# Rotary embedding in the sliding-window branch: the half-swap moves from a TensorE matmul to SBUF-to-SBUF DMAs on the Pool queue

A Trainium2 kernel in raw Bass, reviewed for correctness before it was run.

## The reference

~~~python
import math
import jax
import jax.numpy as jnp
from jax import lax
import numpy as np
D_MODEL = 1024
BATCH = 1
SEQ = 512
DEPTH = 2
CHUNK = 64
NORM_EPS = 1e-6
L2_EPS = 1e-6
D_FF = 2816
MACARON_WEIGHT = 0.5
DN_HEADS = 4
DN_HEAD_DIM = 128
DN_WIDTH = DN_HEADS * DN_HEAD_DIM
CONV_K = 4
SWA_Q_HEADS = 8
SWA_KV_HEADS = 2
SWA_GROUP = SWA_Q_HEADS // SWA_KV_HEADS
SWA_HEAD_DIM = 64
SWA_Q_WIDTH = SWA_Q_HEADS * SWA_HEAD_DIM
SWA_KV_WIDTH = SWA_KV_HEADS * SWA_HEAD_DIM
SWA_WINDOW = 128
WINDOW_CHUNKS = SWA_WINDOW // CHUNK
ROPE_THETA = 10000.0
MIX_SPLIT_SIZES = (DN_WIDTH, DN_WIDTH, DN_WIDTH, DN_WIDTH, DN_HEADS, DN_HEADS,
                   SWA_Q_WIDTH, SWA_KV_WIDTH, SWA_KV_WIDTH, D_MODEL, D_MODEL)
MIX_IN_WIDTH = sum(MIX_SPLIT_SIZES)
kernel_name = "hybrid_gdn_swa_macaron_block"
def rms_norm(x, gain):
    xf = x.astype(jnp.float32)
    y = xf * lax.rsqrt(jnp.mean(xf * xf, axis=-1, keepdims=True) + NORM_EPS)
    return (y * gain.astype(jnp.float32)).astype(x.dtype)
def l2_norm(x):
    return x * lax.rsqrt(jnp.sum(x * x, axis=-1, keepdims=True) + L2_EPS)
def swiglu(u, w_in, w_out):
    gate, up = jnp.split(u @ w_in, 2, axis=-1)
    return (jax.nn.silu(gate) * up) @ w_out
def causal_depthwise_conv(x, w):
    k = w.shape[0]
    s = x.shape[1]
    xp = jnp.pad(x, ((0, 0), (k - 1, 0), (0, 0)))
    return sum(xp[:, j:j + s] * w[j] for j in range(k))
def apply_rope(t, cos, sin):
    half = t.shape[-1] // 2
    tf = t.astype(jnp.float32)
    t1, t2 = tf[..., :half], tf[..., half:]
    c = cos[None, :, None, :]
    s_ = sin[None, :, None, :]
    return jnp.concatenate([t1 * c - t2 * s_, t2 * c + t1 * s_], axis=-1)
def to_chunks(t, n):
    b = t.shape[0]
    return jnp.moveaxis(t.reshape((b, n, CHUNK) + t.shape[2:]), 3, 2)
def gated_delta_rule(q, k, v, g, beta):
    b, s, h, dk = q.shape
    dv = v.shape[-1]
    n = s // CHUNK
    qc = to_chunks(q * dk ** -0.5, n)
    kc = to_chunks(k, n)
    vc = to_chunks(v, n)
    gc = jnp.cumsum(to_chunks(g, n), axis=-1)
    bc = to_chunks(beta, n)
    idx = jnp.arange(CHUNK)
    causal = idx[:, None] >= idx[None, :]
    strict = idx[:, None] > idx[None, :]
    decay = jnp.exp(jnp.where(causal, gc[..., :, None] - gc[..., None, :], -jnp.inf))
    k_beta = kc * bc[..., None]
    v_beta = vc * bc[..., None]
    lower = jnp.where(strict, jnp.einsum('bnhid,bnhjd->bnhij', k_beta, kc) * decay, 0.0)
    a_mat = jnp.eye(CHUNK, dtype=jnp.float32) + lower
    rhs = jnp.concatenate([v_beta, k_beta * jnp.exp(gc)[..., None]], axis=-1)
    sol = lax.linalg.triangular_solve(a_mat, rhs, left_side=True, lower=True, unit_diagonal=True)
    u_c, w_c = sol[..., :dv], sol[..., dv:]
    attn_qk = jnp.einsum('bnhid,bnhjd->bnhij', qc, kc) * decay
    def step(state, inp):
        q_i, k_i, u_i, w_i, g_i, a_i = inp
        v_new = u_i - jnp.einsum('bhcd,bhde->bhce', w_i, state)
        o = (jnp.einsum('bhcd,bhde->bhce', q_i * jnp.exp(g_i)[..., None], state)
             + jnp.einsum('bhij,bhje->bhie', a_i, v_new))
        g_last = g_i[..., -1]
        state = (state * jnp.exp(g_last)[..., None, None]
                 + jnp.einsum('bhcd,bhce->bhde', k_i * jnp.exp(g_last[..., None] - g_i)[..., None], v_new))
        return state, o
    xs = tuple(jnp.moveaxis(t, 1, 0) for t in (qc, kc, u_c, w_c, gc, attn_qk))
    _, o = lax.scan(step, jnp.zeros((b, h, dk, dv), jnp.float32), xs)
    o = jnp.moveaxis(jnp.moveaxis(o, 0, 1), 2, 3)
    return o.reshape(b, s, h, dv)
def deltanet_branch(q, k, v, z, beta_logit, alpha_logit, conv_w, a_log, dt_bias, out_norm):
    b, s, _ = q.shape
    qkv = jax.nn.silu(causal_depthwise_conv(jnp.concatenate([q, k, v], axis=-1), conv_w))
    qkv = qkv.astype(jnp.float32).reshape(b, s, 3, DN_HEADS, DN_HEAD_DIM)
    qh = l2_norm(qkv[:, :, 0])
    kh = l2_norm(qkv[:, :, 1])
    vh = qkv[:, :, 2]
    beta = jax.nn.sigmoid(beta_logit.astype(jnp.float32))
    g = -jnp.exp(a_log.astype(jnp.float32)) * jax.nn.softplus(
        alpha_logit.astype(jnp.float32) + dt_bias.astype(jnp.float32))
    o = gated_delta_rule(qh, kh, vh, g, beta)
    zh = z.astype(jnp.float32).reshape(b, s, DN_HEADS, DN_HEAD_DIM)
    o = rms_norm(o, out_norm) * jax.nn.silu(zh)
    return o.reshape(b, s, DN_WIDTH)
def swa_sink_branch(q, k, v, sinks, cos, sin):
    b, s, _ = q.shape
    n = s // CHUNK
    qh = apply_rope(q.reshape(b, s, SWA_Q_HEADS, SWA_HEAD_DIM), cos, sin)
    kh = apply_rope(k.reshape(b, s, SWA_KV_HEADS, SWA_HEAD_DIM), cos, sin)
    vh = v.astype(jnp.float32).reshape(b, s, SWA_KV_HEADS, SWA_HEAD_DIM)
    pad = (WINDOW_CHUNKS - 1) * CHUNK
    kp = jnp.pad(kh, ((0, 0), (pad, 0), (0, 0), (0, 0)))
    vp = jnp.pad(vh, ((0, 0), (pad, 0), (0, 0), (0, 0)))
    kb = jnp.concatenate([kp[:, j * CHUNK:j * CHUNK + s].reshape(b, n, CHUNK, SWA_KV_HEADS, SWA_HEAD_DIM)
                          for j in range(WINDOW_CHUNKS)], axis=2)
    vb = jnp.concatenate([vp[:, j * CHUNK:j * CHUNK + s].reshape(b, n, CHUNK, SWA_KV_HEADS, SWA_HEAD_DIM)
                          for j in range(WINDOW_CHUNKS)], axis=2)
    qb = qh.reshape(b, n, CHUNK, SWA_KV_HEADS, SWA_GROUP, SWA_HEAD_DIM)
    scores = jnp.einsum('bnqkgd,bnjkd->bnkgqj', qb, kb) * SWA_HEAD_DIM ** -0.5
    chunk_ids = jnp.arange(n)[:, None] - (WINDOW_CHUNKS - 1) + jnp.arange(WINDOW_CHUNKS)[None, :]
    key_valid = jnp.repeat(chunk_ids >= 0, CHUNK, axis=1)
    scores = jnp.where(key_valid[None, :, None, None, None, :], scores, -jnp.inf)
    sink = sinks.astype(jnp.float32).reshape(SWA_KV_HEADS, SWA_GROUP)[None, None, :, :, None, None]
    m = jnp.maximum(jnp.max(scores, axis=-1, keepdims=True), sink)
    p = jnp.exp(scores - m)
    probs = p / (jnp.sum(p, axis=-1, keepdims=True) + jnp.exp(sink - m))
    out = jnp.einsum('bnkgqj,bnjkd->bnqkgd', probs, vb)
    return out.reshape(b, s, SWA_Q_WIDTH)
def setup_inputs(seed: int = 0) -> dict:
    key = jax.random.key(seed)
    ks = jax.random.split(key, 24)
    f32 = jnp.float32
    def dense(k, fan_in, fan_out):
        return jax.random.normal(k, (DEPTH, fan_in, fan_out), f32) * fan_in ** -0.5
    def gain(k, n):
        return 1.0 + 0.02 * jax.random.normal(k, (DEPTH, n), f32)
    dt = jnp.exp(jax.random.uniform(ks[10], (DEPTH, DN_HEADS), f32, math.log(1e-3), math.log(1e-1)))
    return {
        "x": jax.random.normal(ks[0], (BATCH, SEQ, D_MODEL), f32),
        "ffn1_pre_norm": gain(ks[1], D_MODEL),
        "ffn1_w_in": dense(ks[2], D_MODEL, 2 * D_FF),
        "ffn1_w_out": dense(ks[3], D_FF, D_MODEL),
        "ffn1_post_norm": gain(ks[4], D_MODEL),
        "mix_pre_norm": gain(ks[5], D_MODEL),
        "mix_w_in": dense(ks[6], D_MODEL, MIX_IN_WIDTH),
        "dn_conv_w": jax.random.normal(ks[7], (DEPTH, CONV_K, 3 * DN_WIDTH), f32) * CONV_K ** -0.5,
        "dn_a_log": jnp.log(jax.random.uniform(ks[8], (DEPTH, DN_HEADS), f32, 1.0, 16.0)),
        "dn_dt_bias": dt + jnp.log(-jnp.expm1(-dt)),
        "dn_out_norm": gain(ks[9], DN_HEAD_DIM),
        "swa_sinks": jax.random.normal(ks[11], (DEPTH, SWA_Q_HEADS), f32),
        "w_branch_a": dense(ks[12], DN_WIDTH, D_MODEL),
        "w_branch_b": dense(ks[13], SWA_Q_WIDTH, D_MODEL),
        "mix_w_out": dense(ks[14], D_MODEL, D_MODEL),
        "mix_post_norm": gain(ks[15], D_MODEL),
        "ffn2_pre_norm": gain(ks[16], D_MODEL),
        "ffn2_w_in": dense(ks[17], D_MODEL, 2 * D_FF),
        "ffn2_w_out": dense(ks[18], D_FF, D_MODEL),
        "ffn2_post_norm": gain(ks[19], D_MODEL),
    }
def reference(x, ffn1_pre_norm, ffn1_w_in, ffn1_w_out, ffn1_post_norm, mix_pre_norm, mix_w_in,
              dn_conv_w, dn_a_log, dn_dt_bias, dn_out_norm, swa_sinks, w_branch_a, w_branch_b,
              mix_w_out, mix_post_norm, ffn2_pre_norm, ffn2_w_in, ffn2_w_out, ffn2_post_norm):
    s = x.shape[1]
    half = SWA_HEAD_DIM // 2
    inv_freq = ROPE_THETA ** (-jnp.arange(half, dtype=jnp.float32) / half)
    ang = jnp.arange(s, dtype=jnp.float32)[:, None] * inv_freq[None, :]
    cos, sin = jnp.cos(ang), jnp.sin(ang)
    split_points = [int(p) for p in np.cumsum(MIX_SPLIT_SIZES)[:-1]]
    for l in range(DEPTH):
        x = x + MACARON_WEIGHT * rms_norm(
            swiglu(rms_norm(x, ffn1_pre_norm[l]), ffn1_w_in[l], ffn1_w_out[l]), ffn1_post_norm[l])
        u = rms_norm(x, mix_pre_norm[l])
        (dq, dk, dv, dz, db, da, sq, sk, sv, gate_a, gate_b) = jnp.split(u @ mix_w_in[l], split_points, axis=-1)
        y_a = deltanet_branch(dq, dk, dv, dz, db, da, dn_conv_w[l], dn_a_log[l], dn_dt_bias[l],
                              dn_out_norm[l]).astype(x.dtype)
        y_b = swa_sink_branch(sq, sk, sv, swa_sinks[l], cos, sin).astype(x.dtype)
        merged = (jax.nn.sigmoid(gate_a) * (y_a @ w_branch_a[l])
                  + jax.nn.sigmoid(gate_b) * (y_b @ w_branch_b[l]))
        x = x + rms_norm(merged @ mix_w_out[l], mix_post_norm[l])
        x = x + MACARON_WEIGHT * rms_norm(
            swiglu(rms_norm(x, ffn2_pre_norm[l]), ffn2_w_in[l], ffn2_w_out[l]), ffn2_post_norm[l])
    return x
_drawn_inputs = setup_inputs
def setup_inputs(seed=0):
    import zlib
    import numpy as np
    out = dict(_drawn_inputs(seed))
    spreads = {}
    factors = {'ffn1_post_norm': 2.955,
     'dn_out_norm': 8.839,
     'swa_sinks': 8.0,
     'ffn2_pre_norm': 4.145,
     'ffn2_post_norm': 16.281,
     'mix_post_norm': 3.0}
    for name, (base, spread) in spreads.items():
        noise = np.random.default_rng([zlib.crc32(name.encode()), seed]).standard_normal(out[name].shape)
        drawn = base * np.exp(spread * noise) if base else spread * noise
        out[name] = jnp.asarray(drawn.astype(out[name].dtype))
    for name, factor in factors.items():
        out[name] = (out[name] * factor).astype(out[name].dtype)
    return out
~~~

## The kernel before

This version passed the check below.

Parts that the change does not touch are left out, as marked.

~~~python
import concourse.bass as bass
from concourse import mybir
from contextlib import ExitStack
DEPTH, SEQ, D, FF = 2, 512, 1024, 2816
P = 128
KT = D // P
FT = FF // P
TT = SEQ // P
CH = 64
NCH = SEQ // CH
H = 4
EPS = 1e-6
DK_SCALE = float(P) ** -0.5
SWA_SCALE = float(CH) ** -0.5
RING = 4
RAWS = 2
A_CHUNKS = (FT // 2) * (KT // 2)
B_CHUNKS = 24
M_CHUNKS = 56
LAYER_CHUNKS = 2 * (A_CHUNKS + B_CHUNKS) + M_CHUNKS
CHUNK_A = (0, A_CHUNKS + B_CHUNKS + M_CHUNKS)
CHUNK_M = A_CHUNKS + B_CHUNKS
M_UNITS = 36 * 4 + 4 * 2 + 16 * 4
LAYER_UNITS = 2 * 4 * (A_CHUNKS + B_CHUNKS) + M_UNITS
UNIT_A = (0, 4 * (A_CHUNKS + B_CHUNKS) + M_UNITS)
UNIT_M = 4 * (A_CHUNKS + B_CHUNKS)
M_TILES = 38 + 16 + 8
FFN_TILES = 2 * FT + KT
LAYER_TILES = 2 * FFN_TILES + M_TILES
TILE_A = (0, FFN_TILES + M_TILES)
TILE_M = FFN_TILES
HALVES = range(16, 20)
def ends(L, n):
    return L == DEPTH - 1 and n == 2
def out_ks(i):
    return (i,) if i < 2 else (2 * i - 2, 2 * i - 1)
def m_unit(j):
    return UNIT_M + (4 * j if j < 16 else 64 + 2 * (j - 16) if j < 20 else 72 + 4 * (j - 20))
G_PRE, G_POST = (0, 16), (8, 24)
G_MIXPRE, G_MIXPOST = 32, 40
C_CONV = 48
C_ONORM = 96
C_ALOG, C_DT, C_SINK = 97, 101, 105
C_BA = 109
NPAR = C_BA + 64
K_ID, K_ONE, K_TRI, K_STRICT, K_ROT = (P * i for i in range(5))
K_S64 = 5 * P
K_I64, K_TRI64, K_M01 = K_S64, K_S64 + 64, K_S64 + 128
K_I8 = K_S64 + 192
K_LEV = K_I8 + 8
LEVELS = 6
NCONST = K_LEV + 64 * LEVELS
def mix_steps():
    s = {j: [] for j in range(M_CHUNKS)}
    s[3] = [("xnorm",), ("evac", 0), ("evac", 1), ("evac", 2), ("ba",), ("evac", 3), ("conv", 0)]
    s[4] = [("bat",), ("gprep",), ("silu", 0), ("conv", 1)]
    s[5] = [("gsum",), ("conv", 2), ("silu", 1)]
    s[6] = [("conv", 3), ("silu", 2), ("decay", 0), ("decay", 1)]
    s[7] = [("evac", 4), ("evac", 5), ("evac", 6), ("evac", 7), ("silu", 3), ("off", 0), ("off", 1), ("conv", 4)]
    s[8] = [("ktr", 0), ("ktr", 1), ("conv", 5), ("silu", 4)]
    s[9] = [("ktr", 2), ("ktr", 3), ("knorm",), ("conv", 6), ("silu", 5)]
    s[10] = [("conv", 7), ("silu", 6), ("kk", 0), ("kk", 1)]
    s[11] = [("evac", 8), ("evac", 9), ("evac", 10), ("evac", 11), ("silu", 7), ("kk", 2), ("kk", 3), ("conv", 8)]
    s[12] = [("conv", 9), ("silu", 8), ("inv1", 0), ("inv1", 1)]
    s[13] = [("conv", 10), ("silu", 9), ("lst", 0), ("invp", 0, 1), ("invp", 1, 1)]
    s[14] = [("conv", 11), ("silu", 10), ("lst", 1), ("invd", 0, 1), ("invd", 1, 1)]
    s[15] = [("evac", 12), ("evac", 13), ("evac", 14), ("evac", 15), ("silu", 11), ("lst", 2),
             ("invp", 0, 2), ("invp", 1, 2)]
    s[16] = [("lst", 3), ("lq",), ("rope", 0), ("rope", 1), ("invd", 0, 2), ("invd", 1, 2)]
    s[17] = [("rope", 2), ("rope", 3), ("invp", 0, 3), ("invp", 1, 3), ("vtr", 0), ("vtr", 1), ("amask",)]
    s[18] = [("qk", 0), ("qk", 1), ("invd", 0, 3), ("invd", 1, 3), ("vtr", 2)]
    s[19] = [("evac", 16), ("evac", 17), ("qk", 2), ("qk", 3), ("invp", 0, 4), ("invp", 1, 4), ("vtr", 3), ("rope", 4)]
    s[20] = [("invd", 0, 4), ("invd", 1, 4), ("vwin", 0), ("vwin", 1)]
    s[21] = [("invp", 0, 5), ("invp", 1, 5)]
# ... lines 75 to 102 left out
MIX_STEPS = mix_steps()
def banks_of(step):
# ... lines 105 to 107 left out
    if k == "lst":
        return (5,) if x == 0 else ()
    if k in ("decay", "vx"):
        return (6 + x,)
    if k == "off":
        return (4 + x,)
    if k == "ktr":
        return ((6, 7, 4, 6)[x],)
    if k == "kk":
        return ((7, 4, 6, 7)[x],)
    if k == "qk":
        return (2 + x % 2,)
    if k == "inv1":
        return (6 + x,)
    if k in ("invp", "zx"):
        return (4,) if x == 0 else (6,)
    if k == "invd":
        return (7, 4) if x == 0 else (6, 7)
    if k == "rope":
        return (2 + x % 2,) if x < 4 else (5,)
    if k == "wt":
        return (7,) if x % 2 == 0 else (4,)
    if k == "pt":
        return (6,)
    if k == "pv":
        return (7,)
    if k in ("sv", "otr"):
        return (4,)
    if k == "so":
        return ((7,) if x else ()) + (6,) + ((4,) if x < TT - 1 else ())
    return ()
def count_uses():
    seen, use = {b: 0 for b in (2, 3, 4, 5, 6, 7)}, {}
    for j in range(M_CHUNKS):
        for step in MIX_STEPS[j]:
            for b in banks_of(step):
                use[step, b] = seen[b]
                seen[b] += 1
    for h in range(1, 4):
        use[("lst", h), 5] = use[("lst", 0), 5]
    return use, seen
USE, USES = count_uses()
def block_cols(v, lev, odd):
# ... lines 151 to 161 left out
def trunk(nc, wstream, xT, par, consts, rope, out):
    f32, f32r = mybir.dt.float32, mybir.dt.float32r
    ALU, ACT, AX = mybir.AluOpType, mybir.ActivationFunctionType, mybir.AxisListType
    ctx = ExitStack()
    with ctx:
# ... lines 167 to 171 left out
        X_AT, HHI_AT, HLO_AT = 0, 16 * kb, 60 * kb
# ... lines 173 to 209 left out
        Z = at("Z", [P, 16, CH], 48 * kb)
        S = at("S", [P, H, P], 48 * kb)
# ... lines 212 to 215 left out
        NN = at("NN", [P, 16, P], 60 * kb)
# ... lines 217 to 236 left out
        ps = ctx.enter_context(nc.psum_tensor("ps", [P, 8 * SEQ], f32))
        def bank(b, lo=0, n=SEQ, p0=0, p1=P):
            return ps[p0:p1, b * SEQ + lo:b * SEQ + lo + n]
        x_home = nc.dram_tensor("x_home", [P, KT, SEQ], f32).ap()
        def sem(name, per, grant=0):
            return Signal(ctx.enter_context(nc.semaphore(name)), per, grant)
# ... lines 243 to 281 left out
        l_sq = sem("l_sq", 4)
        l_stat = sem("l_stat", 4)
        g_act = sem("g_act", 1)
        g_dve = sem("g_dve", 3)
        ea_done = sem("ea_done", 1)
        gs_done = sem("gs_done", 1)
        gs01_done = sem("gs01_done", 1)
        ba_hi = sem("ba_hi", 1)
        ba_lo = sem("ba_lo", 1)
        ssk_done = sem("ssk_done", 4)
        msk_done = sem("msk_done", 1)
        rinv_done = sem("rinv_done", 1)
        w_done = sem("w_done", 1)
        n_masked = sem("n_masked", 1)
        a_masked = sem("a_masked", 1)
        a_zero = sem("a_zero", 1)
        skz_zero = sem("skz_zero", 1)
        zf_zero = sem("zf_zero", 1)
        zf_copied = sem("zf_copied", 1)
        c_done = sem("c_done", 2 * LEVELS)
        p_zero = sem("p_zero", 2 * LEVELS - 2)
        z1_done = sem("z1_done", 2)
        rot_cos = sem("rot_cos", 5)
        roped = sem("roped", 5)
        eq_done = sem("eq_done", 1)
        sc_max = sem("sc_max", 8)
        p_norm = sem("p_norm", 8)
        es_done = sem("es_done", 8)
        s_new = sem("s_new", 3)
        sso_done = sem("sso_done", 4)
        mo_done = sem("mo_done", 4)
        ro_done = sem("ro_done", 4)
        on_done = sem("on_done", 4)
        z_tanh = sem("z_tanh", 4)
        z_done = sem("z_done", 4)
        gate_done = sem("gate_done", 16)
        ys_hi = sem("ys_hi", 8)
        ys_lo = sem("ys_lo", 8)
        mg_done = sem("mg_done", 8)
        mg_hi = sem("mg_hi", 8)
        mg_lo = sem("mg_lo", 8)
        out_done = sem("out_done", 0)
        ident, ones = con[:, K_ID:K_ID + P], con[:, K_ONE:K_ONE + P]
        i64 = con[:, K_I64:K_I64 + 64]
        def chunks(v):
            return v.rearrange("p (n c) -> p n c", c=CH)
        def attn_in(i):
            return sq[:, :, i, :] if i < 4 else chunks(sk[:, :])
        def many(v, n):
            return v.rearrange("p (a c) -> p a c", a=1).to_broadcast([P, n, 64])
        def pc(layer, col, n=1):
            return prm[:, bass.ds(layer * NPAR + col, n)]
        ROW = {"x0": 0, "y0": 1, "x1": 2, "y1": 3, "x2": 4, "y2": 5}
        block = ctx.enter_context(nc.Block())
        @block.sync
        def _(sp):
            sp.dma_start(prm[:, :], par).then_inc(par_in.h, 16)
            for i in range(4):
                sp.dma_start(x[:, 2 * i:2 * i + 2, :], xT[:, 2 * i:2 * i + 2, :]).then_inc(x_in[i].h, 16)
                if i < RAWS:
                    sp.dma_start(raw[:, i, :], wstream[i]).then_inc(raw_ready[i].h, 16)
            sp.dma_start(con[:, :], consts).then_inc(con_in.h, 16)
            sp.wait_ge(split_done.h, split_done.at(0, 1))
            sp.dma_start(raw[:, 0, :], wstream[2]).then_inc(raw_ready[2].h, 16)
# ... lines 346 to 365 left out
        def _(pe):
# ... lines 367 to 372 left out
            def first_chunk(L, c, s, outs, u0, bank_free):
                pe.wait_ge(split_done.h, split_done.at(L, c + 1))
                for i in range(2):
                    pe.wait_ge(u_lo.h, u_lo.at(L, u0 + 2 * s + i + 1))
                    for m, o in enumerate(outs):
                        if s == 0 and i == 0:
                            pe.wait_ge(tile_read.h, tile_read.at(L, bank_free + m + 1))
                        k = 2 * s + i
                        last = mm3(o, s, i * len(outs) + m, uhi[:, k, :], ulo[:, k, :], k == 0, k == KT - 1)
# ... lines 382 to 412 left out
            def ffn(L, f):
                def group_in(it, odd, norm=False):
                    for s in range(4):
                        def before(m, s=s):
                            if s == 0:
                                if norm and m == 0:
                                    pe.wait_ge(tile_read.h, tile_read.at(L, TILE_A[f]))
                                    x_stat(L, 2 * f)
                                if norm and m == 2:
# ... lines 422 to 424 left out
                                elif not (norm and m == 0):
                                    pe.wait_ge(tile_read.h, tile_read.at(L, it * 4 + (TILE_A[f] - 8 + m + 1)))
                        chunk(L, it * 4 + (CHUNK_A[f] + s), s, [bank(4 * odd + m) for m in range(4)], (2 * s, 2 * s + 1),
                              uhi, ulo, 0, KT, before)
# ... lines 429 to 436 left out
                for grp in range(2):
                    outs = [bank(4 * (1 - grp) + m) for m in range(4)]
                    for i in range(12):
                        ks = out_ks(i)
                        def before(m, i=i, ks=ks):
                            if i == 0:
                                pe.wait_ge(tile_read.h, tile_read.at(L, tb - 8 + 4 * grp + m + 1))
                            if m == 0 and grp == 0:
                                pe.wait_ge(h_lo.h, h_lo.at(L, f * FT + ks[-1] + 1))
                        chunk(L, 12 * grp + (CHUNK_A[f] + A_CHUNKS + i), i % RING, outs, ks, hhi, hlo, 0, FT, before)
                y_norm(L, 2 * f)
            def use(L, step, b):
                pe.wait_ge(misc_out[b].h, misc_out[b].at(L, USE[step, b]))
            def done(ins, b):
                ins.then_inc(misc[b].h, 1)
            def free_of_waits():
                pe.sem_inc(pe_begun.h, 1)
            def mixer(L):
                def got(step, b):
                    pe.wait_ge(misc_out[b].h, misc_out[b].at(L, USE[step, b] + 1))
                def half(v, a, i):
                    return v[CH * a:CH * a + CH, i, :]
                def do(step):
# ... lines 460 to 497 left out
                    elif k == "lst":
# ... lines 499 to 502 left out
                        for t in range(TT):
                            last = pe.matmul(bank(5, 4 * t + h, 1), tmp[:, 2 + h % 2, t * P:(t + 1) * P], ones[:, 0:1], start=True, stop=True)
                        last.then_inc(l_stat.h, 1)
                        if h == 3:
                            pe.sem_inc(misc[5].h, 1)
# ... lines 508 to 526 left out
                    elif k == "invp":
# ... lines 528 to 536 left out
                        for c in range(8 * i, 8 * i + 8):
                            for a in range(2):
                                last = pe.matmul(bank(b, (c % 8) * 32, 32, CH * a, CH * a + CH),
                                                 half(Cs, a, c), block_cols(half(Zt, a, c), lev, 0), start=True, stop=True)
                        done(last, b)
                    elif k == "invd":
                        i, lev = step[1], step[2]
                        got(("invp", i, lev), banks_of(("invp", i, lev))[0])
                        for n, b in enumerate(banks_of(step)):
                            use(L, step, b)
                            free_of_waits()
                            for c in range(8 * i, 8 * i + 8):
                                for a in range(1 if n and lev == LEVELS - 1 else 2):
                                    lh, rh = (Pm, Z) if n == 0 else (Z, Pm)
                                    last = pe.matmul(bank(b, (c % 8) * 32, 32, CH * a, CH * a + CH),
                                                     half(lh, a, c), block_cols(half(rh, a, c), lev, 1 - n), start=True, stop=True)
                            done(last, b)
                    elif k in ("ktr", "vtr"):
                        t, b = step[1], banks_of(step)[0]
                        use(L, step, b)
                        pe.wait_ge(silu_done.h, silu_done.at(L, 8 if k == "vtr" else 4))
                        for h in range(H):
                            src = kq[:, 0, h, t * P:(t + 1) * P] if k == "ktr" else vT[:, h, t * P:(t + 1) * P]
                            last = pe.transpose(bank(b, h * P, P), src, ident)
                        done(last, b)
                    elif k == "rope":
                        i, b = step[1], banks_of(step)[0]
                        use(L, step, b)
                        pe.wait_ge(tile_read.h, tile_read.at(L, TILE_M + (16 if i < 4 else 17)))
                        done(pe.matmul(bank(b), con[:, K_ROT:K_ROT + P], attn_in(i), start=True, stop=True), b)
                    elif k == "vwin":
                        i = step[1]
                        use(L, step, 5)
                        pe.wait_ge(tile_read.h, tile_read.at(L, TILE_M + 18))
                        free_of_waits()
                        for n in range(4 * i, 4 * i + 4):
                            lo, w = (CH * (n - 1), P) if n else (0, CH)
                            last = pe.transpose(bank(5, (n % 4) * P, P, 0, w), sv[:, lo:lo + w], ident)
                        done(last, 5)
                    elif k == "vx":
                        i = step[1]
                        use(L, step, 6 + i)
                        for b in banks_of(("invd", i, LEVELS - 1)):
                            got(("invd", i, LEVELS - 1), b)
                        free_of_waits()
                        for c in range(8 * i, 8 * i + 8):
                            last = pe.matmul(bank(6 + i, (c % 8) * CH, CH, CH, P), NN[0:CH, c, CH:P], Zt[0:CH, c, :], start=True, stop=True)
                        done(last, 6 + i)
                    elif k == "zx":
                        i, b = step[1], banks_of(step)[0]
                        use(L, step, b)
                        got(("vx", i), 6 + i)
                        free_of_waits()
# ... lines 590 to 603 left out
                    elif k == "sc":
                        n = step[1]
                        lo, w = (CH * (n - 1), P) if n else (0, CH)
                        use(L, step, 5)
                        pe.wait_ge(roped.h, roped.at(L, 5))
                        pe.wait_ge(skz_zero.h, skz_zero.at(L, 1))
                        free_of_waits()
# ... lines 611 to 678 left out
                for j in range(M_CHUNKS):
# ... lines 680 to 682 left out
                    elif j < 40:
# ... lines 684 to 686 left out
                        def before(m, j=j, i=i, g0=g0):
                            if i == 0:
                                prev = (g0 + m - 4 if g0 <= 16 else 14 + m if g0 == 18 and m > 1 else 16 + m if g0 == 18 else g0 + m - 4)
                                pe.wait_ge(tile_read.h, tile_read.at(L, TILE_M + prev + 1 if g0 else TILE_M - 8 + m + 1))
                                if g0 == 18 and m > 1:
                                    pe.wait_ge(misc_out[m].h, misc_out[m].at(L, USES[m]))
                        chunk(L, c, j % RING, [bank(m) for m in range(nt)], (2 * i, 2 * i + 1), uhi, ulo, 0, KT, before)
                    elif j < 48:
                        grp, i = (j - 40) // 2, j % 2
                        y = (ybhi, yblo) if grp < 2 else (yahi, yalo)
                        def before(m, grp=grp, i=i):
                            if i == 0:
                                pe.wait_ge(tile_read.h, tile_read.at(L, TILE_M + 38 + 4 * grp + m - 4 + 1))
                            if m == 0 and grp % 2 == 0:
                                pe.wait_ge(ys_lo.h, ys_lo.at(L, 4 * (grp // 2) + 2 * i + 2))
                        chunk(L, c, j % RING, [bank(m) for m in range(4)], (2 * i, 2 * i + 1), *y, 0, 4, before)
                    else:
                        grp, i = (j - 48) // 4, j % 4
                        def before(m, grp=grp, i=i):
                            if i == 0 and grp == 1:
                                pe.wait_ge(tile_read.h, tile_read.at(L, TILE_M + 50 + m + 1))
                            if i == 0 and grp == 0:
                                pe.wait_ge(misc_out[4 + m].h, misc_out[4 + m].at(L, USES[4 + m]))
# ... lines 710 to 720 left out
        def _(act):
# ... lines 722 to 727 left out
            linked = [0]
            def link(L, ins):
                linked[0] += 1
                ins.then_inc(act_link.h, 1)
# ... lines 732 to 758 left out
            def group_out(L, f, it):
                for i in range(2):
                    act.wait_ge(tile_read.h, tile_read.at(L, it * 4 + (TILE_A[f] + 2 * i + 1)))
                    act.activation(tmp[:, 4 + i, :], tmp[:, i, :], ACT.Tanh, scale=0.5).then_inc(ff_tanh.h, 1)
                for i in range(2):
# ... lines 764 to 792 left out
            def mixer(L):
                def ready(step, b):
                    act.wait_ge(misc[b].h, misc[b].at(L, USE[step, b] + 1))
                def do(step):
# ... lines 797 to 802 left out
                    elif k == "conv":
                        i = step[1]
                        h = i % 4
                        act.wait_ge(tile_read.h, tile_read.at(L, TILE_M + i + 1))
                        if i == 0:
                            act.wait_ge(pad_zero.h, pad_zero.at(L, 1))
# ... lines 809 to 848 left out
                    elif k == "lst":
# ... lines 850 to 853 left out
                        if h >= 2:
                            act.wait_ge(l_stat.h, l_stat.at(L, h - 1))
                        act.activation(tmp[:, 2 + h % 2, :], kq[:, 1, h, :], ACT.Square).then_inc(l_sq.h, 1)
                    elif k == "invp":
# ... lines 858 to 933 left out
                    elif k == "zsilu":
                        i = step[1]
                        act.wait_ge(tile_read.h, tile_read.at(L, TILE_M + 18 + i + 1))
                        if i >= 2:
                            act.wait_ge(z_done.h, z_done.at(L, i - 1))
                        act.activation(tmp[:, i % 2, :], z[:, i, :], ACT.Tanh, scale=0.5).then_inc(z_tanh.h, 1)
                    elif k == "evac" and 22 <= step[1] < 38:
                        i = step[1]
                        act.wait_ge(tile_read.h, tile_read.at(L, TILE_M + i + 1))
                        act.activation(gates[:, i - 22, :], tmp[:, 4 + i % 2, :], ACT.Tanh, scale=0.5).then_inc(gate_done.h, 1)
                    elif k == "ybs":
# ... lines 945 to 982 left out
        def _(dve):
# ... lines 984 to 987 left out
            linked = [0]
            def link(L, ins):
                linked[0] += 1
                ins.then_inc(dve_link.h, 1)
# ... lines 992 to 1019 left out
            def boundary(L, n):
# ... lines 1021 to 1027 left out
                for k in range(KT):
# ... lines 1029 to 1031 left out
                    dve.scalar_tensor_tensor(tmp[:, 4, :], y, pc(L, post + k), rrow[:, :], ALU.mult, ALU.mult) \
                       .then_inc(tile_read.h, 1)
                    if k and not ends(L, n):
                        u_part(L, n, k - 1, gain(k - 1))
                    base = (TILE_A[0] + 2 * FT, TILE_M + 54, TILE_A[1] + 2 * FT)[n]
                    dve.wait_ge(tile_read.h, tile_read.at(L, base + k + 1))
                    dve.tensor_tensor(x[:, k, :], x[:, k, :], tmp[:, 4, :], ALU.add).then_inc(x_new.h, 1)
                    if k > 1 and not ends(L, n):
# ... lines 1040 to 1043 left out
            def group_out(L, f, it, odd):
                for i in range(2):
                    for w in range(2):
                        dve.wait_ge(gemm_done.h, gemm_done.at(L, it * 16 + (UNIT_A[f] + 12 + 2 * i + w + 1)))
                        dve.tensor_tensor(tmp[:, 2 * w + i, :], bank(4 * odd + 2 * i + w), rrow[:, :], ALU.mult).then_inc(tile_read.h, 1)
                for i in range(2):
                    dve.wait_ge(ff_tanh.h, ff_tanh.at(L, it * 2 + (f * FT + i + 1)))
                    dve.wait_ge(tile_read.h, tile_read.at(L, it * 4 + (TILE_A[f] + 4)))
                    dve.scalar_tensor_tensor(tmp[:, i, :], tmp[:, 4 + i, :], 1.0, tmp[:, i, :], ALU.add, ALU.mult).then_inc(ff_silu.h, 1)
                    dve.wait_ge(ff_silu.h, ff_silu.at(L, it * 2 + (f * FT + i + 1)))
# ... lines 1054 to 1083 left out
            def mixer(L):
                def ready(step, b):
                    dve.wait_ge(misc[b].h, misc[b].at(L, USE[step, b] + 1))
                def got(step, b):
# ... lines 1088 to 1090 left out
                def do(step):
# ... lines 1092 to 1123 left out
                    elif k == "evac":
# ... lines 1125 to 1129 left out
                        if i < 38:
# ... lines 1131 to 1148 left out
                            if 12 <= i < 16:
                                src, by = chunks(src), chunks(by)
                            dve.tensor_tensor(dst, src, by, ALU.mult).then_inc(tile_read.h, 1)
                        elif i < 46:
                            i -= 38
# ... lines 1154 to 1156 left out
                            dve.scalar_tensor_tensor(m1[i // 4][:, i % 4, :], gates[:, 8 + i, :], 1.0, bank(b), ALU.add, ALU.mult) \
                               .then_inc(tile_read.h, 1)
                        else:
                            i -= 46
                            if i >= 2:
                                dve.wait_ge(mg_lo.h, mg_lo.at(L, i - 1))
                            dve.scalar_tensor_tensor(tmp[:, 4 + i % 2, :], gates[:, i, :], 1.0, bank(b), ALU.add, ALU.mult) \
                               .then_inc(tile_read.h, 1)
                            dve.wait_ge(tile_read.h, tile_read.at(L, TILE_M + 46 + i + 1))
                            dve.tensor_tensor(tmp[:, 4 + i % 2, :], tmp[:, 4 + i % 2, :], m1[i // 4][:, i % 4, :], ALU.add).then_inc(mg_done.h, 1)
                            dve.wait_ge(mg_hi.h, mg_hi.at(L, i + 1))
# ... lines 1168 to 1187 left out
                    elif k == "lq":
                        dve.wait_ge(l_stat.h, l_stat.at(L, 4))
                        dve.tensor_scalar(eqs[:, :], bank(5, 0, 16), P * EPS, 4 * P * EPS * EPS, ALU.mult, ALU.add).then_inc(eq_done.h, 1)
                        dve.wait_ge(eq_done.h, eq_done.at(L, 1))
# ... lines 1192 to 1226 left out
                    elif k == "invd":
# ... lines 1228 to 1233 left out
                            got(("invd", i, lev - 1), banks_of(("invd", i, lev - 1))[0])
                            got(("invd", i, lev - 1), banks_of(("invd", i, lev - 1))[1])
                        bs = banks_of(step)
                        for b in bs:
                            ready(step, b)
                        for odd, v, b in zip((1, 0), (Z, Zt), bs):
                            p1 = CH if v is Zt and lev == LEVELS - 1 else P
                            part = block_cols(v[0:p1, s8, :], lev, odd)
                            dve.tensor_tensor(part, part, half_cols(bank(b, 0, 256, 0, p1), lev), ALU.subtract).then_inc(misc_out[b].h, 1)
                    elif k == "ktr":
                        t, b = step[1], banks_of(step)[0]
                        ready(step, b)
                        got(("gsum",), 5)
                        src = bank(b).rearrange("p (h d) -> p h d", d=P)
                        dve.wait_ge(ssk_done.h, ssk_done.at(L, t + 1))
                        dve.tensor_tensor(kte[:, t, :, :], src, cols(exs, 4 * t, 4, P), ALU.mult)
                        dve.tensor_tensor(ktl[:, t, :, :], src, cols(exs, 16 + 4 * t, 4, P), ALU.mult).then_inc(misc_out[b].h, 1)
                    elif k == "rope":
                        i, b = step[1], banks_of(step)[0]
                        ready(step, b)
                        dve.wait_ge(rope_in.h, rope_in.at(L, 16))
                        link(L, dve.tensor_tensor(tmp[:, 2 + i % 2, :], bank(b), rcs[:, 1, :], ALU.mult))
                        dve.wait_ge(rot_cos.h, rot_cos.at(L, i + 1))
                        if i < 4:
                            dve.tensor_tensor(attn_in(i), chunks(tmp[:, 2 + i % 2, :]), chunks(tmp[:, i % 2, :]), ALU.add).then_inc(roped.h, 1)
                        else:
                            dve.tensor_tensor(skz[0:CH, 0, :], tmp[0:CH, 2, :], tmp[0:CH, 0, :], ALU.add)
                            dve.tensor_tensor(skz[CH:P, 1, :], tmp[CH:P, 2, :], tmp[CH:P, 0, :], ALU.add).then_inc(roped.h, 1)
                        dve.wait_ge(roped.h, roped.at(L, i + 1))
                        dve.sem_inc(misc_out[b].h, 1)
                    elif k == "sc":
                        n = step[1]
                        w = P if n else CH
                        ready(step, 5)
                        link(L, dve.reduce_max(mx[:, 0:4], bank(5).rearrange("p (a c) -> p a c", c=P)[:, :, 0:w], AX.X))
                        link(L, dve.scalar_tensor_tensor(mx[:, 4:8], mx[:, 0:4], SWA_SCALE, pc(L, C_SINK, 4), ALU.mult, ALU.max))
                        link(L, dve.tensor_scalar(mneg[:, 0:4], mx[:, 4:8], -1.0, None, ALU.mult))
                        dve.tensor_tensor(mneg[:, 4:8], pc(L, C_SINK, 4), mneg[:, 0:4], ALU.add).then_inc(sc_max.h, 1)
                        dve.wait_ge(es_done.h, es_done.at(L, n + 1))
                        got(step, 5)
                        link(L, dve.tensor_tensor(rden[:, 0:4], sm[:, 0:4], es[:, 0:4], ALU.add))
                        link(L, dve.reciprocal(rden[:, 4:8], rden[:, 0:4]))
                        dve.tensor_tensor(pexp[:, :, 0:w], pexp[:, :, 0:w], cols(rden, 4, 4, w), ALU.mult).then_inc(p_norm.h, 1)
                    elif k == "sv":
                        t = step[1]
                        ready(step, 4)
                        dve.wait_ge(w_done.h, w_done.at(L, 1))
                        dve.tensor_tensor(vn[:, :, :], bank(4).rearrange("p (h d) -> p h d", d=P), cols(wcol, 4 * t, 4, P), ALU.mult) \
                           .then_inc(misc_out[4].h, 1)
                    elif k == "so":
                        t = step[1]
                        if t < TT - 1:
                            ready(step, 4)
                            if t == 0:
                                last = dve.tensor_copy(S[:, :, :], bank(4).rearrange("p (h d) -> p h d", d=P))
# ... lines 1289 to 1359 left out
        def _(pool):
            pool.memset(neghalf[:, :], -0.5)
            pool.memset(half[:, :], 0.5).then_inc(prepared.h, 1)
            pool.wait_ge(prepared.h, 1)
            linked = [0]
# ... lines 1365 to 1367 left out
            def mixer(L):
                def do(step):
# ... lines 1370 to 1372 left out
                    elif k == "knorm":
                        pool.wait_ge(msk_done.h, msk_done.at(L, 1))
                        pool.tensor_tensor(rinv[:, :], msk[:, :], half[:, :], ALU.pow).then_inc(rinv_done.h, 1)
                        pool.wait_ge(w_done.h, w_done.at(L, 1))
                        for i in range(2):
# ... lines 1378 to 1401 left out
                    elif k in ("inv1", "invp"):
# ... lines 1403 to 1408 left out
                        else:
                            b = 6 + i if lev == 1 else banks_of(("invp", i, lev - 1))[0]
                            last = ("inv1", i) if lev == 1 else ("invp", i, lev - 1)
                            pool.wait_ge(misc[b].h, misc[b].at(L, USE[last, b] + 1))
                            if lev == 1:
                                pool.wait_ge(z1_done.h, z1_done.at(L, i + 1))
                        pool.tensor_tensor(Cs[:, s8, :], NN[:, s8, 0:CH], many(con[:, K_LEV + 64 * lev:K_LEV + 64 * lev + 64], 8),
                                           ALU.mult).then_inc(c_done.h, 1)
                        if lev > 1:
                            used = ("invd", i, lev - 1)
                            pool.wait_ge(misc[banks_of(used)[1]].h, misc[banks_of(used)[1]].at(L, USE[used, banks_of(used)[1]] + 1))
                            pool.sem_inc(pool_begun.h, 1)
                        if lev:
                            pool.memset(Pm[:, s8, :], 0.0).then_inc(p_zero.h, 1)
                    elif k == "rope":
                        i = step[1]
                        if i == 0:
                            pool.wait_ge(rope_in.h, rope_in.at(L, 16))
                            pool.wait_ge(silu_done.h, silu_done.at(L, 12))
                        if i >= 2:
                            pool.wait_ge(roped.h, roped.at(L, i - 1))
                        pool.wait_ge(tile_read.h, tile_read.at(L, TILE_M + (12 + i if i < 4 else 16) + 1))
                        pool.tensor_tensor(chunks(tmp[:, i % 2, :]), attn_in(i), chunks(rcs[:, 0, :]), ALU.mult).then_inc(rot_cos.h, 1)
                pool.wait_ge(u_lo.h, u_lo.at(L, 8))
                pool.sem_inc(pool_begun.h, 1)
                pool.dma_start(x_home, x[:, :, :]).then_inc(x_out.h, 16)
                pool.dma_start(rcs[:, :, :], rope).then_inc(rope_in.h, 16)
                pool.memset(cv[:, :, 0:3], 0.0).then_inc(pad_zero.h, 1)
                pool.memset(attnT[:, :, 0:CH], 0.0).then_inc(a_zero.h, 1)
                pool.memset(skz[:, :, :], 0.0).then_inc(skz_zero.h, 1)
                for j in range(M_CHUNKS):
                    for step in MIX_STEPS[j]:
                        do(step)
                    if j == 47:
                        pool.wait_ge(mg_done.h, mg_done.at(L, 8))
                        pool.wait_ge(gemm_done.h, gemm_done.at(L, m_unit(44)))
                        pool.wait_ge(x_out.h, x_out.at(L, 16))
                        pool.sem_inc(pool_begun.h, 1)
                        pool.dma_start(x[:, :, :], x_home).then_inc(x_back.h, 16)
                power(L, "y1", rc, 4)
            for L in range(DEPTH):
                power(L, "x0", rcx, 4)
                power(L, "y0", rc, 4)
                mixer(L)
                power(L, "x2", rcx, 4)
                power(L, "y2", rc, 4)
DVE_LINKS = 71
ACT_LINKS = 2
POOL_LINKS = 2
def constants():
    import numpy as np
    i = np.arange(P)
    c = np.zeros((P, NCONST), np.float32)
    c[:, K_ID:K_ID + P] = np.eye(P)
    c[:, K_ONE:K_ONE + P] = 1.0
    c[:, K_TRI:K_TRI + P] = i[:, None] <= i[None, :]
    c[:, K_STRICT:K_STRICT + P] = i[:, None] > i[None, :]
    half = CH // 2
    for m in range(P):
        d = m % CH
        c[m + half if d < half else m - half, K_ROT + m] = -1.0 if d < half else 1.0
    r, q = (i % CH)[:, None], np.arange(CH)[None, :]
    c[:, K_I64:K_I64 + 64] = r == q
    c[:, K_TRI64:K_TRI64 + 64] = r <= q
    c[:, K_M01:K_M01 + 64] = (i[:, None] < CH) | (r <= q)
    c[:16, K_I8:K_I8 + 8] = (i[:16, None] % 8) == np.arange(8)[None, :]
    for lev in range(LEVELS):
        s = 1 << lev
        c[:, K_LEV + 64 * lev:K_LEV + 64 * lev + 64] = (r // (2 * s) == q // (2 * s)) & (r % (2 * s) < s) & (q % (2 * s) >= s)
    inv = np.float32(10000.0) ** (-np.arange(half, dtype=np.float32) / np.float32(half))
    ang = np.arange(SEQ, dtype=np.float32)[None, :] * inv.astype(np.float32)[:, None]
    rope = np.stack([np.tile(np.cos(ang), (4, 1)), np.tile(np.sin(ang), (4, 1))], 1)
    return c, np.ascontiguousarray(rope.astype(np.float32))
def lay_out(a):
    import numpy as np
    ws = np.zeros((DEPTH * LAYER_CHUNKS + 3, P, 1024), np.float32)
    par = np.zeros((P, (DEPTH + 1) * NPAR), np.float32)
    heads = [np.r_[CH * t:CH * t + CH, CH * (t + 4):CH * (t + 4) + CH] for t in range(4)]
    for l in range(DEPTH):
        c = [l * LAYER_CHUNKS]
        def put(w, k, tiles):
            b = np.stack([w[P * kk:P * kk + P, t] for kk in k for t in tiles], 1)
            ws[c[0], :, :b.shape[1] * P] = b.reshape(P, -1)
            c[0] += 1
        def ffn(w_in, w_out):
            for g in range(FT // 2):
                tiles = [np.arange(o + P * (2 * g + i), o + P * (2 * g + i) + P) for i in range(2) for o in (0, FF)]
                for s in range(4):
                    put(w_in, (2 * s, 2 * s + 1), tiles)
            for g in range(2):
# ... lines 1499 to 1501 left out
        def cols(o, n):
            return [np.arange(o + P * m, o + P * m + P) for m in range(n)]
        ffn(a["ffn1_w_in"][l], a["ffn1_w_out"][l])
        w = a["mix_w_in"][l]
# ... lines 1506 to 1538 left out
def kernel(**inputs):
# ... lines 1540 to 1549 left out
    for name, v in (("wstream", ws), ("xT", xT), ("par", par), ("con", con), ("rope", rope)):
        arrays[f"in_{name}_dram"] = v
        args.append(nc.dram_tensor(f"in_{name}_dram", v.shape, _mybir.dt.from_np(v.dtype), kind="ExternalInput").ap())
    args.append(nc.dram_tensor("out_0_dram", (P, KT, SEQ), _mybir.dt.float32, kind="ExternalOutput").ap())
# ... lines 1554 to 1558 left out
~~~

## The change

The rotate-half step of RoPE used a matmul with a signed permutation matrix, which took PSUM banks 2, 3 and 5 and TensorE time. This version swaps the 32-partition halves with four Pool-issued DMAs per tile into `tmp[:, 2 + i % 2, :]`. The sign moves into the sine table, so DVE only multiplies and adds. The permutation constant, the PE step and the bank bookkeeping for rope are removed, and a new semaphore `turned` tells DVE when the swapped tile has landed.

~~~diff
--- before.py
+++ after.py
@@ -42,10 +42,10 @@
 C_ONORM = 96
 C_ALOG, C_DT, C_SINK = 97, 101, 105
 C_BA = 109
 NPAR = C_BA + 64
-K_ID, K_ONE, K_TRI, K_STRICT, K_ROT = (P * i for i in range(5))
-K_S64 = 5 * P
+K_ID, K_ONE, K_TRI, K_STRICT = (P * i for i in range(4))
+K_S64 = 4 * P
 K_I64, K_TRI64, K_M01 = K_S64, K_S64 + 64, K_S64 + 128
 K_I8 = K_S64 + 192
 K_LEV = K_I8 + 8
 LEVELS = 6
@@ -122,10 +122,8 @@
     if k in ("invp", "zx"):
         return (4,) if x == 0 else (6,)
     if k == "invd":
         return (7, 4) if x == 0 else (6, 7)
-    if k == "rope":
-        return (2 + x % 2,) if x < 4 else (5,)
     if k == "wt":
         return (7,) if x % 2 == 0 else (4,)
     if k == "pt":
         return (6,)
@@ -302,8 +300,9 @@
         p_zero = sem("p_zero", 2 * LEVELS - 2)
         z1_done = sem("z1_done", 2)
         rot_cos = sem("rot_cos", 5)
         roped = sem("roped", 5)
+        turned = sem("turned", 64 * 5)
         eq_done = sem("eq_done", 1)
         sc_max = sem("sc_max", 8)
         p_norm = sem("p_norm", 8)
         es_done = sem("es_done", 8)
@@ -558,13 +557,8 @@
                         for h in range(H):
                             src = kq[:, 0, h, t * P:(t + 1) * P] if k == "ktr" else vT[:, h, t * P:(t + 1) * P]
                             last = pe.transpose(bank(b, h * P, P), src, ident)
                         done(last, b)
-                    elif k == "rope":
-                        i, b = step[1], banks_of(step)[0]
-                        use(L, step, b)
-                        pe.wait_ge(tile_read.h, tile_read.at(L, TILE_M + (16 if i < 4 else 17)))
-                        done(pe.matmul(bank(b), con[:, K_ROT:K_ROT + P], attn_in(i), start=True, stop=True), b)
                     elif k == "vwin":
                         i = step[1]
                         use(L, step, 5)
                         pe.wait_ge(tile_read.h, tile_read.at(L, TILE_M + 18))
@@ -1248,20 +1242,18 @@
                         dve.wait_ge(ssk_done.h, ssk_done.at(L, t + 1))
                         dve.tensor_tensor(kte[:, t, :, :], src, cols(exs, 4 * t, 4, P), ALU.mult)
                         dve.tensor_tensor(ktl[:, t, :, :], src, cols(exs, 16 + 4 * t, 4, P), ALU.mult).then_inc(misc_out[b].h, 1)
                     elif k == "rope":
-                        i, b = step[1], banks_of(step)[0]
-                        ready(step, b)
+                        i = step[1]
                         dve.wait_ge(rope_in.h, rope_in.at(L, 16))
-                        link(L, dve.tensor_tensor(tmp[:, 2 + i % 2, :], bank(b), rcs[:, 1, :], ALU.mult))
+                        dve.wait_ge(turned.h, turned.at(L, 64 * (i + 1)))
+                        link(L, dve.tensor_tensor(tmp[:, 2 + i % 2, :], tmp[:, 2 + i % 2, :], rcs[:, 1, :], ALU.mult))
                         dve.wait_ge(rot_cos.h, rot_cos.at(L, i + 1))
                         if i < 4:
                             dve.tensor_tensor(attn_in(i), chunks(tmp[:, 2 + i % 2, :]), chunks(tmp[:, i % 2, :]), ALU.add).then_inc(roped.h, 1)
                         else:
                             dve.tensor_tensor(skz[0:CH, 0, :], tmp[0:CH, 2, :], tmp[0:CH, 0, :], ALU.add)
                             dve.tensor_tensor(skz[CH:P, 1, :], tmp[CH:P, 2, :], tmp[CH:P, 0, :], ALU.add).then_inc(roped.h, 1)
-                        dve.wait_ge(roped.h, roped.at(L, i + 1))
-                        dve.sem_inc(misc_out[b].h, 1)
                     elif k == "sc":
                         n = step[1]
                         w = P if n else CH
                         ready(step, 5)
@@ -1426,9 +1418,14 @@
                             pool.wait_ge(rope_in.h, rope_in.at(L, 16))
                             pool.wait_ge(silu_done.h, silu_done.at(L, 12))
                         if i >= 2:
                             pool.wait_ge(roped.h, roped.at(L, i - 1))
+                        else:
+                            pool.wait_ge(l_stat.h, l_stat.at(L, 4))
                         pool.wait_ge(tile_read.h, tile_read.at(L, TILE_M + (12 + i if i < 4 else 16) + 1))
+                        for q in range(4):
+                            p, r = 32 * q, 32 * (q ^ 1)
+                            pool.dma_start(chunks(tmp[:, 2 + i % 2, :])[p:p + 32], attn_in(i)[r:r + 32]).then_inc(turned.h, 16)
                         pool.tensor_tensor(chunks(tmp[:, i % 2, :]), attn_in(i), chunks(rcs[:, 0, :]), ALU.mult).then_inc(rot_cos.h, 1)
                 pool.wait_ge(u_lo.h, u_lo.at(L, 8))
                 pool.sem_inc(pool_begun.h, 1)
                 pool.dma_start(x_home, x[:, :, :]).then_inc(x_out.h, 16)
@@ -1463,11 +1460,8 @@
     c[:, K_ONE:K_ONE + P] = 1.0
     c[:, K_TRI:K_TRI + P] = i[:, None] <= i[None, :]
     c[:, K_STRICT:K_STRICT + P] = i[:, None] > i[None, :]
     half = CH // 2
-    for m in range(P):
-        d = m % CH
-        c[m + half if d < half else m - half, K_ROT + m] = -1.0 if d < half else 1.0
     r, q = (i % CH)[:, None], np.arange(CH)[None, :]
     c[:, K_I64:K_I64 + 64] = r == q
     c[:, K_TRI64:K_TRI64 + 64] = r <= q
     c[:, K_M01:K_M01 + 64] = (i[:, None] < CH) | (r <= q)
@@ -1476,9 +1470,9 @@
         s = 1 << lev
         c[:, K_LEV + 64 * lev:K_LEV + 64 * lev + 64] = (r // (2 * s) == q // (2 * s)) & (r % (2 * s) < s) & (q % (2 * s) >= s)
     inv = np.float32(10000.0) ** (-np.arange(half, dtype=np.float32) / np.float32(half))
     ang = np.arange(SEQ, dtype=np.float32)[None, :] * inv.astype(np.float32)[:, None]
-    rope = np.stack([np.tile(np.cos(ang), (4, 1)), np.tile(np.sin(ang), (4, 1))], 1)
+    rope = np.stack([np.tile(np.cos(ang), (4, 1)), np.concatenate([-np.sin(ang), np.sin(ang)] * 2)], 1)
     return c, np.ascontiguousarray(rope.astype(np.float32))
 def lay_out(a):
     import numpy as np
     ws = np.zeros((DEPTH * LAYER_CHUNKS + 3, P, 1024), np.float32)
~~~

## The check

The check is the build for the chip, then a run in the instruction-level simulator with its race detector on. The run must end, and the outputs must be finite and agree with the reference within bounds. The ways it can end:

A. it passes
B. a data race: two accesses to the same memory (SBUF, PSUM or DRAM) that nothing orders, a PSUM bank conflict among them
C. a semaphore race: a wait that different increments can meet, or an increment or clear that is not ordered with a wait and can change what the wait sees
D. deadlock or hang: instructions wait on each other for ever, whether the build finds the cycle, the simulator stops, or the run times out
E. NaN or inf turns up in an output or on the way
F. wrong values: finite, but they differ from the reference by more than the check allows
G. a read of memory that was never written or still holds another tile's data, or an access out of bounds
H. the build refuses the kernel: no space, an operand or instruction that the hardware rules do not allow, or a check of the builder such as low-precision accumulation
I. the chip stops the program with an error

## The review, before the run

**Values.** The old matrix gave `-x[m+32]` in the low half of each 64 and `+x[m-32]` in the high half. The DMAs copy partitions `32*(q^1)` to `32*q`, which is the same swap without sign. The table `np.concatenate([-np.sin(ang), np.sin(ang)] * 2)` has 128 rows signed -,+,-,+. The result is the same.

**Shapes.** Both DMA sides are `[32, 8, 64]`, with partitions in dim 0 and 256-byte runs. That makes 256 runs per DMA, which is safe.

**Banks 2 and 3.** `qk` 0 and 1 are now their first misc users, and the PE wait on `TILE_M + 16` is gone. The order still holds. `invp(0,3)` in `s[17]` uses bank 4, so `use` waits for DVE's read of `invd(0,2)`. DVE runs that after `evac` 14 and 15 of `s[15]`.

**Bank 5 and counts.** `vtr` 3 is now followed directly by `vwin`. `USE` and `USES` are recomputed from `banks_of`, so the waits shown on them follow. DVE keeps one `link` per rope, so `DVE_LINKS` stands.

**`tmp` rows 2 and 3 before rope.** ACT writes them in `lst` and PE reads them. Pool waits `l_stat.at(L, 4)` for i = 0 and 1, which covers the last PE read.

**Reuse of `tmp` rows.** Tile i waits `roped.at(L, i - 1)`, so DVE has finished tile i-2 in the same row. This is safe provided DVE's own waits are sound.

**Source tiles.** `tile_read` covers the evacuation of tiles 12 to 16 before each DMA reads it.

**Deadlock.** Pool's new wait on `l_stat` depends only on ACT and PE `lst` steps, which come earlier in the step list. No cycle was found.

**Semaphore `turned`: least trusted.** Each tile issues four DMAs, each `.then_inc(turned.h, 16)`. That gives 64 per tile and 320 per layer, so the totals match `64 * 5`.

DVE waits `turned.at(L, 64 * (i + 1))`. That is exact only if no DMA of tile i+1 can increment before every DMA of tile i has finished.

Pool does not ensure that:
- Tile 0 issues its four DMAs and then a `tensor_tensor`. That instruction does not wait for the DMAs.
- Tile 1 takes the `else` branch. It waits only for `l_stat` (already met) and `tile_read` at 14, then issues four more on the same semaphore.
- Eight DMAs worth 128 can therefore be in flight while DVE waits for 64.
- Three DMAs of tile 0 plus one of tile 1 also make 64. So do partial counts from many, since each DMA's 16 arrives as sixteen separate increments.

The pattern repeats. Tile 2 needs only `roped` at 1, so it may overlap tile 1 against the wait for 128. Tile 3 overlaps tile 2 in the same way. Only the last wait, at 320, is unambiguous within its layer.

Sharing the Pool queue does not help. The Trainium skill's "DMA: Bandwidth & Descriptors" page says that DMAs on one queue do not complete in order. It also says that two in flight on one semaphore can meet a wait early, and it asks for one semaphore per in-flight slot. The surrounding code keeps to that with `x_in[i]`, `raw_ready[i]`, `x_out`, `rope_in` and `x_back`.

The consequence is that DVE may multiply `tmp[:, 2, :]` before one quarter has landed. It may also overwrite `attn_in(0)` while a DMA still reads it. `rot_cos` orders only Pool's arithmetic, not the DMAs. A checker of semaphore determinism should object at the first `turned` wait. One that looks only at memory would call it a data race. One that treats a queue as FIFO would let it through.

Two semaphores chosen by `i % 2` would fix it, because `roped` at i-1 already proves that tile i-2 landed.

Chances: A 0.13, B 0.10, C 0.69, D 0.02, E 0.01, F 0.01, G 0.01, H 0.03, I 0.00

Forecast: C

## The result

The version failed with a semaphore race.

~~~text
SemaphoreRace: DVE (I-13609) waits for semaphore $181 turned >= 64, which can be met by Pool (I-16322) (incremented it to 16), Pool (I-16323) (incremented it to 32), Pool (I-16324) (incremented it to 48), Pool (I-16325) (incremented it to 64) and also by Pool (I-16329) (incremented it to 80), Pool (I-16330) (incremented it to 96), Pool (I-16331) (incremented it to 112), Pool (I-16332) (incremented it to 128): on hardware the wait may pass after either.
~~~

## The repair

A later version passed the same check. Against the failing version:

~~~diff
--- before.py
+++ after.py
@@ -295,19 +295,19 @@
         a_zero = sem("a_zero", 1)
         skz_zero = sem("skz_zero", 1)
         zf_zero = sem("zf_zero", 1)
         zf_copied = sem("zf_copied", 1)
         c_done = sem("c_done", 2 * LEVELS)
         p_zero = sem("p_zero", 2 * LEVELS - 2)
         z1_done = sem("z1_done", 2)
         rot_cos = sem("rot_cos", 5)
         roped = sem("roped", 5)
-        turned = sem("turned", 64 * 5)
+        turned = [sem("turned0", 64 * 3), sem("turned1", 64 * 2)]
         eq_done = sem("eq_done", 1)
         sc_max = sem("sc_max", 8)
         p_norm = sem("p_norm", 8)
         es_done = sem("es_done", 8)
         s_new = sem("s_new", 3)
         sso_done = sem("sso_done", 4)
         mo_done = sem("mo_done", 4)
         ro_done = sem("ro_done", 4)
         on_done = sem("on_done", 4)
@@ -1239,19 +1239,19 @@
                         ready(step, b)
                         got(("gsum",), 5)
                         src = bank(b).rearrange("p (h d) -> p h d", d=P)
                         dve.wait_ge(ssk_done.h, ssk_done.at(L, t + 1))
                         dve.tensor_tensor(kte[:, t, :, :], src, cols(exs, 4 * t, 4, P), ALU.mult)
                         dve.tensor_tensor(ktl[:, t, :, :], src, cols(exs, 16 + 4 * t, 4, P), ALU.mult).then_inc(misc_out[b].h, 1)
                     elif k == "rope":
                         i = step[1]
                         dve.wait_ge(rope_in.h, rope_in.at(L, 16))
-                        dve.wait_ge(turned.h, turned.at(L, 64 * (i + 1)))
+                        dve.wait_ge(turned[i % 2].h, turned[i % 2].at(L, 64 * (i // 2 + 1)))
                         link(L, dve.tensor_tensor(tmp[:, 2 + i % 2, :], tmp[:, 2 + i % 2, :], rcs[:, 1, :], ALU.mult))
                         dve.wait_ge(rot_cos.h, rot_cos.at(L, i + 1))
                         if i < 4:
                             dve.tensor_tensor(attn_in(i), chunks(tmp[:, 2 + i % 2, :]), chunks(tmp[:, i % 2, :]), ALU.add).then_inc(roped.h, 1)
                         else:
                             dve.tensor_tensor(skz[0:CH, 0, :], tmp[0:CH, 2, :], tmp[0:CH, 0, :], ALU.add)
                             dve.tensor_tensor(skz[CH:P, 1, :], tmp[CH:P, 2, :], tmp[CH:P, 0, :], ALU.add).then_inc(roped.h, 1)
                     elif k == "sc":
                         n = step[1]
@@ -1418,19 +1418,19 @@
                             pool.wait_ge(rope_in.h, rope_in.at(L, 16))
                             pool.wait_ge(silu_done.h, silu_done.at(L, 12))
                         if i >= 2:
                             pool.wait_ge(roped.h, roped.at(L, i - 1))
                         else:
                             pool.wait_ge(l_stat.h, l_stat.at(L, 4))
                         pool.wait_ge(tile_read.h, tile_read.at(L, TILE_M + (12 + i if i < 4 else 16) + 1))
                         for q in range(4):
                             p, r = 32 * q, 32 * (q ^ 1)
-                            pool.dma_start(chunks(tmp[:, 2 + i % 2, :])[p:p + 32], attn_in(i)[r:r + 32]).then_inc(turned.h, 16)
+                            pool.dma_start(chunks(tmp[:, 2 + i % 2, :])[p:p + 32], attn_in(i)[r:r + 32]).then_inc(turned[i % 2].h, 16)
                         pool.tensor_tensor(chunks(tmp[:, i % 2, :]), attn_in(i), chunks(rcs[:, 0, :]), ALU.mult).then_inc(rot_cos.h, 1)
                 pool.wait_ge(u_lo.h, u_lo.at(L, 8))
                 pool.sem_inc(pool_begun.h, 1)
                 pool.dma_start(x_home, x[:, :, :]).then_inc(x_out.h, 16)
                 pool.dma_start(rcs[:, :, :], rope).then_inc(rope_in.h, 16)
                 pool.memset(cv[:, :, 0:3], 0.0).then_inc(pad_zero.h, 1)
                 pool.memset(attnT[:, :, 0:CH], 0.0).then_inc(a_zero.h, 1)
                 pool.memset(skz[:, :, :], 0.0).then_inc(skz_zero.h, 1)
                 for j in range(M_CHUNKS):
~~~

## Why

**Fault.** All five tiles of a layer post to one semaphore, `turned = sem("turned", 64 * 5)`. For each tile Pool issues four DMAs, each `.then_inc(turned.h, 16)`. DVE waits `turned.at(L, 64 * (i + 1))`. That threshold means "tile i has landed" only if no DMA of tile i+1 can increment before every DMA of tile i has finished.

**Order of events.** In Pool's order, `("rope", 0)` and `("rope", 1)` stand together in `s[16]`.

1. Tile 0 issues four DMAs and then a `tensor_tensor`, which does not wait for them.
2. Tile 1 takes the `else` branch. It waits on `l_stat` at 4, which tile 0 already waited for, and on `tile_read` at `TILE_M + 14`. Neither depends on DVE's rope step.
3. Tile 1 issues four more DMAs on the same semaphore.

Up to eight DMAs, worth 128, can then be outstanding while DVE waits for 64. Any four of them make 64.

**The message.** The counts start at 16, so I-16322 to I-16325 are the first four increments: tile 0 of layer 0. I-16329 to I-16332 raise the count to 80 through 128 and are tile 1's. The three numbers between fit the `tensor_tensor` and tile 1's two waits. Tile 2 is not listed: it waits `roped.at(L, 1)`, which DVE raises only after passing the wait for 64.

**Later waits.** On the code printed, the thresholds 128 and 192 have the same fault. Tiles 2 and 3 are also adjacent for Pool, and apart from `tile_read` for tiles evacuated in `s[15]`, each waits only for `roped` of the tile two back.

The wait at 256 appears covered, on the steps printed, by tile 4's own `tile_read` wait: `TILE_M + 17` needs DVE's `("evac", 16)` of `s[19]`, which DVE reaches after its rope 3 in `s[17]`. A second route leads to the same order:
- Before `("rope", 4)`, Pool runs `("invp", 1, 4)`, which waits for PE's second bank of `("invd", 1, 3)`, bank 7.
- PE's `use` of bank 7 needs DVE's `("invd", 0, 3)` from `s[18]`.
- DVE reaches that only after its rope 3 in `s[17]`.

The message reports only the first wait, so this reading is not run.

**Repair.** Three places change: the declaration `[sem("turned0", 64 * 3), sem("turned1", 64 * 2)]`, the DMA's `.then_inc(turned[i % 2].h, 16)`, and DVE's `turned[i % 2].at(L, 64 * (i // 2 + 1))`.

Tiles 0, 2 and 4 now wait for 64, 128 and 192 on one semaphore; tiles 1 and 3 wait for 64 and 128 on the other. Tile i+2 still waits for `roped` at i+1, which DVE raises after passing tile i's wait. So at each wait within a layer, the increments that can be issued on that semaphore before DVE passes bring the count to exactly the threshold. The wait can pass only when all of them have arrived.

This is a cure, and it still allows two tiles in flight. The `roped` line was already there and is what makes two semaphores enough.

The signed sine table, the removed matrix, the freed banks and the `l_stat` wait have nothing to do with the fault. They are the same in the version that passes.

**Not settled.** No run shows what values the failing version would have produced. The body of `Signal` and the order between one layer's last tile and the next layer's first are not printed; the repaired version's pass speaks for both.

## On a chip

Yes, it can do harm: the Trainium skill's "DMA: Bandwidth & Descriptors" page says that DMAs on one queue need not finish in order, and reports stale partitions on trn2 when two in-flight DMAs shared a semaphore. By the code, DVE could then multiply parts of `tmp[:, 2, :]` that still hold the squares ACT wrote in `lst`, or overwrite `attn_in(0)` while a DMA still reads it. No run on a chip is shown, so how often it would happen is unknown.

## The review in hindsight

The review was right. The deciding step was to ask what holds back tile 1's DMAs while DVE waits for tile 0's. It found only waits that say nothing of tile 0's DMAs: "It waits only for `l_stat` (already met) and `tile_read` at 14, then issues four more on the same semaphore." Its count, "Eight DMAs worth 128 can therefore be in flight while DVE waits for 64", is what the tool reports. Its remedy, two semaphores by `i % 2` resting on `roped`, is the repair that passed.

It did not stop at matching totals: 64 per tile and 320 per layer are correct, and the fault lies elsewhere.

One claim was too wide: "Only the last wait, at 320, is unambiguous within its layer." It passed over tile 4's own wait on `tile_read` at `TILE_M + 17`, which needs DVE's `("evac", 16)` of `s[19]`, after DVE's rope 3 in `s[17]`. Between `("rope", 3)` and `("rope", 4)` Pool also runs `invp` steps. On the printed step lists, `("invp", 1, 4)` waits on PE work that needs DVE's `("invd", 0, 3)`, which stands after DVE's rope 3. So the wait at 256 appears ordered as well. This does not touch the forecast, since 64 is already ambiguous.

## What to carry to other kernels

When an engine step is replaced by DMAs that share one counting semaphore, matching totals are not enough. For each wait, find the line that stops the next batch from incrementing before every DMA of the batch it counts has finished; program order on one DMA queue does not, because completions are not FIFO. Give each in-flight slot its own semaphore, and check that reuse of the slot waits for something the consumer signals after its own wait.
